# A change to a kernel

A Trainium2 kernel in Tile for eight cores. Each change is traced through the code before it is run; then its result is given, and at the end why.

## The inputs

From the reference program:

~~~python
D_MODEL = 1024
BATCH = 1
SEQ = 512
DEPTH = 1
CHUNK = 64
Q_BLOCK = 128
SB_HEADS = 8
SB_HD = 64
SB_DIM = SB_HEADS * SB_HD
ML_HEADS = 4
ML_HD = 128
ML_DIM = ML_HEADS * ML_HD
CONV_W = 4
MEM_LEN = 256
MEM_HEADS = 4
MEM_HD = 128
MEM_DIM = MEM_HEADS * MEM_HD
N_BRANCH = 3
N_KEYS = 128
N_EXPERTS = N_KEYS * N_KEYS
PEER_HEADS = 8
PEER_QDIM = 256
PEER_HALF = PEER_QDIM // 2
PEER_TOPK = 16
PEER_BLOCK = 128
EPS = 1e-6
IN_COLS = 3 * SB_DIM + 3 * ML_DIM + 2 * ML_HEADS + ML_DIM + MEM_DIM + N_BRANCH * D_MODEL
kernel_name = "hybrid_stickbreak_mlstm_memxattn_peer"
_drawn_inputs = setup_float32
def setup_float32(seed: int = 0) -> dict:
    key = jax.random.key(0)
    ks = jax.random.split(key, 26)
    def nrm(k, shape, scale):
        return jax.random.normal(k, shape, jnp.float32) * scale
    L = DEPTH
    return {
        "x": nrm(ks[0], (BATCH, SEQ, D_MODEL), 1.0),
        "mem": nrm(ks[1], (BATCH, MEM_LEN, D_MODEL), 1.0),
        "g_mix": 1.0 + nrm(ks[2], (L, D_MODEL), 0.1),
        "w_in": nrm(ks[3], (L, D_MODEL, IN_COLS), D_MODEL ** -0.5),
        "b_igate": nrm(ks[4], (L, ML_HEADS), 0.1),
        "b_fgate": 3.0 + nrm(ks[5], (L, ML_HEADS), 0.5),
        "conv_w": nrm(ks[6], (L, CONV_W, 2 * ML_DIM), 0.5),
        "conv_b": nrm(ks[7], (L, 2 * ML_DIM), 0.02),
        "ml_norm_g": 1.0 + nrm(ks[8], (L, ML_HD), 0.1),
        "mem_norm_g": 1.0 + nrm(ks[9], (L, D_MODEL), 0.1),
        "w_mem_kv": nrm(ks[10], (L, D_MODEL, 2 * MEM_DIM), D_MODEL ** -0.5),
        "q_norm_g": 1.0 + nrm(ks[11], (L, MEM_HD), 0.1),
        "k_norm_g": 1.0 + nrm(ks[12], (L, MEM_HD), 0.1),
        "w_sb_o": nrm(ks[13], (L, SB_DIM, D_MODEL), SB_DIM ** -0.5),
        "w_ml_o": nrm(ks[14], (L, ML_DIM, D_MODEL), ML_DIM ** -0.5),
        "w_mem_o": nrm(ks[15], (L, MEM_DIM, D_MODEL), MEM_DIM ** -0.5),
        "b_gate": nrm(ks[16], (L, N_BRANCH * D_MODEL), 0.1),
        "w_out": nrm(ks[17], (L, D_MODEL, D_MODEL), D_MODEL ** -0.5),
        "g_ffn": 1.0 + nrm(ks[18], (L, D_MODEL), 0.1),
        "w_peer_q": nrm(ks[19], (L, D_MODEL, PEER_HEADS * PEER_QDIM), D_MODEL ** -0.5),
        "peer_k1": nrm(ks[20], (L, PEER_HEADS, N_KEYS, PEER_HALF), PEER_HALF ** -0.5),
        "peer_k2": nrm(ks[21], (L, PEER_HEADS, N_KEYS, PEER_HALF), PEER_HALF ** -0.5),
        "peer_u": nrm(ks[22], (L, N_EXPERTS, D_MODEL), D_MODEL ** -0.5),
        "peer_v": nrm(ks[23], (L, N_EXPERTS, D_MODEL), 0.5),
    }
def setup_float32(seed=0):
    import zlib
    import numpy as np
    out = dict(_drawn_inputs(seed))
    spreads = {}
    factors = {'b_igate': 64.0, 'conv_b': 3.348, 'q_norm_g': 3.16, 'k_norm_g': 3.259}
    for name, (base, spread) in spreads.items():
        noise = np.random.default_rng([zlib.crc32(name.encode()), seed]).standard_normal(out[name].shape)
        drawn = base * np.exp(spread * noise) if base else spread * noise
        out[name] = __import__('jax').numpy.asarray(drawn.astype(out[name].dtype))
    for name, factor in factors.items():
        out[name] = (out[name] * factor).astype(out[name].dtype)
    return out
def setup_inputs():
    return {k: jnp.asarray(v).astype(jnp.bfloat16) for k, v in setup_float32(0).items()}
~~~

## The kernel

This version passes the check below. Parts that the changes do not touch are left out, as marked.

~~~python
import numpy as np
import ml_dtypes
from concourse import mybir
import concourse.bass as bass
from concourse.kernels.custom_comms.mesh import (
    tile_mesh_allgather_device,
    tile_mesh_alltoall_device,
    tile_mesh_reducescatter_device,
)
AF = mybir.ActivationFunctionType
ALU = mybir.AluOpType
AX = mybir.AxisListType
BF = mybir.dt.bfloat16
F32 = mybir.dt.float32
I32 = mybir.dt.int32
RG = [list(range(8))]
EPS = 1e-6
CAND = [(0, 1, 16, 0), (1, 1, 8, 16), (2, 2, 5, 24), (4, 4, 3, 34), (8, 8, 1, 46)]
NC_ = 54
def input_shard_spec():
    ax = ("core_a", "core_b", "hbm")
    return {"peer_u": (None, ax, None), "peer_v": (None, ax, None)}
def _tables():
    bf = ml_dtypes.bfloat16
    i = np.arange(128)
    ident = np.eye(128)
    trineg = -(i[:, None] >= i[None, :]).astype(np.float32)
    negones = -np.ones((128, 128))
    maskneg = np.where(i[:, None] >= i[None, :], -1e30, 0.0)
    iota = np.tile(i[None, :], (128, 1))
    triuneg = -(i[:, None] <= i[None, :]).astype(np.float32)
    cb = np.concatenate([ident, trineg, negones, maskneg, iota, triuneg], 1).astype(np.float32).astype(bf)
    mm = np.zeros((2, 128, 2, 32), np.float32)
    for r in range(2):
        t = 64 * np.arange(2)[:, None] + 32 * r + np.arange(32)[None, :]
        mm[r] = (t[None] >= i[:, None, None]).astype(np.float32)
    mm = mm.reshape(256, 64).astype(bf)
    sel = np.zeros((8, 128, 2, 128), np.float32)
    for c in range(8):
        sel[c, :, c // 4, :] = ident
    sel = sel.reshape(8 * 128, 256).astype(bf)
    return cb, mm, sel
def kernel(tc, ins, outs):
    nc = tc.nc
    V, A, G, T, S = nc.vector, nc.scalar, nc.gpsimd, nc.tensor, nc.sync
    cb_np, mm_np, sel_np = _tables()
    cb_d = nc.inline_tensor(cb_np, name="tab_cb")
    mm_d = nc.inline_tensor(mm_np, name="tab_mm")
    sel_d = nc.inline_tensor(sel_np, name="tab_sel")
    pid = S.partition_id()
    hid = S.snap(pid // 2)
    rid = S.snap(pid % 2)
    vp = V.partition_id()
    vh = V.snap(vp // 2)
    vr = V.snap(vp % 2)
    ap_ = A.partition_id()
    arr = A.snap(ap_ % 2)
    gp_ = G.partition_id()
    gh = G.snap(gp_ // 2)
    gr_ = G.snap(gp_ % 2)
    tp_ = T.partition_id()
    tro = T.snap((tp_ % 2) * 32)
    toff = T.snap((tp_ % 4) * 128)
    KB = 1024
    ET = mybir.EngineType
    ENG4 = {ET.PE, ET.Activation, ET.DVE, ET.SP}
    with tc.sbuf_pool(name="ar", bufs=1) as ar, tc.sbuf_pool(name="mi", bufs=1) as mi, tc.sbuf_pool(
        name="us", bufs=3
    ) as usp, tc.psum_pool(name="ps", bufs=8) as psp:
        def at(shape, off, name, dtype=BF):
            return ar.tile(shape, dtype, name=name, offset=off)
        def mt(shape, name, dtype=BF):
            return mi.tile(shape, dtype, name=name)
        def ps(shape, dtype=F32):
            return psp.tile(shape, dtype, name="ps", tag="ps")
        with tc.manual_schedule(engines=ENG4 | {ET.Pool}):
            uts = [at([128, 8, 8, 128], 32 * KB, "ut0"), None]
            P0 = 64 * KB
            x_sb = at([128, 4, 1024], P0, "x_sb")
            xna = at([128, 4132], P0 + 8 * KB, "xna")
            xnT = xna[:, 4:4100].rearrange("d (k t) -> d k t", k=8)
            xq = at([128, 8, 256], P0 + 16 * KB + 128, "xq")
            w_sbqk = at([128, 8, 128], P0 + 20 * KB + 128, "w_sbqk")
            w_nat = at([128, 8, 200], P0 + 22 * KB + 128, "w_nat")
            w_mlqk = at([128, 8, 256], P0 + 25 * KB + 512, "w_mlqk")
            w_qo = at([128, 8, 256], P0 + 29 * KB + 512, "w_qo")
            w_gate = at([128, 8, 384], P0 + 33 * KB + 512, "w_gate")
            mem_sb = at([128, 2, 1024], P0 + 40 * KB, "mem_sb")
            memT = at([128, 8, 256], P0 + 44 * KB, "memT")
            w_kv = at([128, 8, 256], P0 + 48 * KB, "w_kv")
            P1 = 116 * KB
            w_sbo = at([128, 4, 1024], P1, "w_sbo")
            w_mlo = at([128, 4, 1024], P1 + 8 * KB, "w_mlo")
            w_memo = at([128, 4, 1024], P1 + 16 * KB, "w_memo")
            cb = mt([128, 768], "cb")
            mmask = mt([128, 64], "mmask")
            sel = mt([128, 256], "sel")
            vecg = mt([8, 128], "vecg")
            vec = mt([32, 128], "vec")
            bg8 = mt([128, 8], "bg8")
            mlg = mt([128, 128], "mlg")
            win = ins["w_in"][0]
            def wsl(col, n):
                return win[:, bass.ds(col, n)].rearrange("(k p) c -> p k c", p=128)
            def rows(ap):
                return ap.rearrange("(k p) c -> p k c", p=128)
            xin = ins["x"][0]
            A.dma_start(out=cb[:, 0:128], in_=cb_d[:, 0:128])
            A.dma_start(out=vecg[:], in_=ins["g_mix"][0].rearrange("(k p) -> k p", p=128))
            for tt in range(4):
                S.dma_start(out=x_sb[:, tt, :], in_=xin[tt * 128 : (tt + 1) * 128, :])
            neghalf = mt([128, 4], "neghalf", F32)
            G.memset(neghalf[:], -0.5)
            wz = at([128, 256], 10304, "wz")
            G.memset(wz[:], 0.0)
            zz = mt([128, 128], "zz")
            G.memset(zz[:], 0.0)
            wps = ps([128, 512])
            for _ in range(11):
                T.matmul(wps[:, 0:256], lhsT=wz[:, 0:128], rhs=wz[:], start=True, stop=True)
            onesr = mt([1, 128], "onesr", F32)
            G.memset(onesr[:], 1.0)
            negtwo = mt([128, 2], "negtwo", F32)
            G.memset(negtwo[:], -2.0)
            epsc = mt([128, 2], "epsc", F32)
            G.memset(epsc[:], EPS)
            rba = mt([128, 548], "rba", F32)
            G.memset(rba[:, 0:4], 0.0)
            G.memset(xna[:, 0:4], 0.0)
            G.memset(rba[:, 516:548], 0.0)
            G.memset(xna[:, 4100:4132], 0.0)
            G.dma_start(out=vec[0:8, :], in_=ins["mem_norm_g"][0].rearrange("(k p) -> k p", p=128))
            G.dma_start(out=vec[8:16, :], in_=ins["g_ffn"][0].rearrange("(k p) -> k p", p=128))
            G.dma_start(out=vec[29:30, :], in_=ins["q_norm_g"][:, :])
            G.dma_start(out=vec[30:31, :], in_=ins["k_norm_g"][:, :])
            G.dma_start(out=vec[16:20, :], in_=ins["conv_w"][0][:, bass.ds(gh * 128, 128)])
            G.dma_start(out=vec[20:24, :], in_=ins["conv_w"][0][:, bass.ds(gh * 128 + 512, 128)])
            G.dma_start(out=vec[24:26, :], in_=ins["conv_b"][0].rearrange("(s c) -> s c", s=2)[:, bass.ds(gh * 128, 128)])
            G.dma_start(out=vec[26:29, :], in_=ins["b_gate"][0, bass.ds(gp_ * 384, 384)].rearrange("(b f) -> b f", b=3))
            identf_ = mt([128, 128], "identf", F32)
            identf = identf_[:]
            S.dma_start(out=w_sbqk[:, :, 0:64], in_=wsl(pid * 64, 64))
            S.dma_start(out=w_sbqk[:, :, 64:128], in_=wsl(pid * 64 + 512, 64))
            S.dma_start(out=cb[:, 128:768], in_=cb_d[:, 128:768])
            S.dma_start(out=w_nat[:, :, 0:64], in_=wsl(pid * 64 + 1024, 64))
            S.dma_start(out=w_nat[:, :, 64:192], in_=wsl(hid * 128 + 2560, 128))
            S.dma_start(out=w_nat[:, :, 192:200], in_=rows(win[:, 3072:3080]))
            S.dma_start(out=bg8[:, 0:4], in_=ins["b_igate"][0:1, :].to_broadcast([128, 4]))
            S.dma_start(out=bg8[:, 4:8], in_=ins["b_fgate"][0:1, :].to_broadcast([128, 4]))
            S.dma_start(out=w_mlqk[:, :, 0:128], in_=wsl(hid * 128 + 1536, 128))
            S.dma_start(out=w_mlqk[:, :, 128:256], in_=wsl(hid * 128 + 2048, 128))
            S.dma_start(out=mem_sb[:], in_=rows(ins["mem"][0]))
            wkvd = ins["w_mem_kv"][0]
            S.dma_start(out=w_kv[:, :, 0:128], in_=rows(wkvd[:, bass.ds(hid * 128, 128)]))
            S.dma_start(out=w_qo[:, :, 0:128], in_=wsl(hid * 128 + 3592, 128))
            S.dma_start(out=w_kv[:, :, 128:256], in_=rows(wkvd[:, bass.ds(hid * 128 + 512, 128)]))
            S.dma_start(out=w_qo[:, :, 128:256], in_=wsl(hid * 128 + 3080, 128))
            S.dma_start(out=mmask[:], in_=mm_d[bass.ds(rid * 128, 128), :])
            S.dma_start(out=mlg[:], in_=ins["ml_norm_g"][0:1, :].to_broadcast([128, 128]))
            S.dma_start(out=w_gate[:], in_=wsl(pid * 384 + 4104, 384))
            ident = cb[:, 0:128]
            trineg = cb[:, 128:256]
            negones = cb[:, 256:384]
            maskneg = cb[:, 384:512]
            iota_bf = cb[:, 512:640]
            triuneg = cb[:, 640:768]
            qz = at([128, 512], 4096, "qz")
            kz = at([128, 512], 5120, "kz")
            vz = at([128, 4, 128], 6144, "vz")
            vaug = at([128, 4, 129], 7168, "vaug")
            qkr = at([128, 2, 515], 8224, "qkr")
            uin = ins["peer_u"][0]
            P1 = 116 * KB
            UOFF = [32 * KB + (8 + e) * 2 * KB for e in range(8)] + [P0 + 4 * KB, P0 + 6 * KB, P0 + 16 * KB, P0 + 18 * KB, P0 + 20 * KB, P0 + 22 * KB, 24 * KB, P1]
            u_t = []
            def u_load(n):
                for _ in range(n):
                    et = len(u_t)
                    u_t.append(at([128, 1024], UOFF[et], "u_%d" % et))
                    S.dma_start(out=u_t[et][:], in_=uin[et * 128 : (et + 1) * 128, :])
            unext = [0]
            def u_step(n, engs="AV"):
                for _ in range(n):
                    et = unext[0]
                    tp = ps([128, 8, 128], BF)
                    for k in range(8):
                        T.transpose(tp[:, k, :], u_t[et][:, k * 128 : (k + 1) * 128], ident)
                    (A.copy if engs[_ % len(engs)] == "A" else V.tensor_copy)(out=uts[et // 8][:, et % 8], in_=tp[:])
                    unext[0] += 1
                    if unext[0] == 8:
                        uts[1] = at([128, 8, 8, 128], 48 * KB, "ut1")
            u_load(8)
            S.dma_start(out=w_sbo[:], in_=rows(ins["w_sb_o"][0]))
            S.dma_start(out=w_mlo[:], in_=rows(ins["w_ml_o"][0]))
            S.dma_start(out=w_memo[:], in_=rows(ins["w_mem_o"][0]))
            def rstd(out, ssq, n, cols, eps=None):
                if eps is None:
                    G.tensor_scalar(out=out, in0=ssq, scalar1=1.0 / n, scalar2=EPS, op0=ALU.mult, op1=ALU.add)
                else:
                    G.tensor_scalar(out=out, in0=ssq, scalar1=1.0 / n, scalar2=None, op0=ALU.mult)
                    G.tensor_tensor(out=out, in0=out, in1=eps, op=ALU.add)
                G.tensor_tensor(out=out, in0=out, in1=neghalf[: out.shape[0], 0:cols], op=ALU.pow)
            st = mt([128, 16], "st", F32)
            A.activation(st[:, 15:16], neghalf[:, 0:1], AF.Softplus)
            gcm_ps = ps([128, 8], BF)
            T.transpose(gcm_ps[:], vecg[:], ident[0:8, 0:8])
            gcm = mt([128, 8], "gcm", F32)
            V.tensor_copy(out=gcm[:], in_=gcm_ps[:])
            V.memset(qz[64:128, :], 0.0)
            V.memset(kz[64:128, :], 0.0)
            V.memset(vz[:], 0.0)
            junk = at([128, 1024], 0, "junk")
            junk2 = at([128, 1024], 2048, "junk2")
            xs = mt([128, 4], "xssq", F32)
            xr = mt([128, 4], "xrstd", F32)
            tps2 = [ps([128, 2, 512], BF) for _ in range(4)]
            tps = [tps2[k // 2][:, k % 2, :] for k in range(8)]
            for tt in range(4):
                if tt != 1:
                    A.activation(junk[:], x_sb[:, tt, :], AF.Square, accum_out=xs[:, tt : tt + 1])
                else:
                    V.scalar_tensor_tensor(
                        out=junk2[:], in0=x_sb[:, tt, :], scalar=1.0, in1=x_sb[:, tt, :],
                        op0=ALU.mult, op1=ALU.mult, accum_out=xs[:, tt : tt + 1],
                    )
                for k in range(8):
                    T.transpose(tps[k][:, tt * 128 : (tt + 1) * 128], x_sb[:, tt, k * 128 : (k + 1) * 128], ident)
            def xnev(k):
                if k >= 6:
                    A.activation(xnT[:, k, :], tps[k], AF.Copy, scale=gcm[:, k : k + 1])
                else:
                    V.tensor_scalar(out=xnT[:, k, :], in0=tps[k], scalar1=gcm[:, k : k + 1], scalar2=None, op0=ALU.mult)
            for k in range(8):
                xnev(k)
            for k2 in (3, 0, 1, 2):
                A.copy(
                    out=xq[:, 2 * k2 : 2 * k2 + 2, :].rearrange("d k (p j) -> d k p j", p=8),
                    in_=tps2[k2][:].rearrange("d k (p t) -> d k p t", p=8)[:, :, :, bass.ds(arr * 32, 32)],
# ... lines 239 to 248 left out
            G.memset(zrow[:], 0.0)
            diag = at([128, 2, 512], P1 + 32 * KB, "diag")
            for i, sc in enumerate((xr, xl)):
                for tt in range(4):
# ... lines 253 to 302 left out
            def halo(ap):
                return ap.rearrange("d (p t) -> d p t", p=8)[:, :, 0:35]
            def mlproj(i):
                pp_ = ps([128, 512])
                pq = pp_[:, 0:280].rearrange("d (p j) -> d p j", p=8)
                for k in range(8):
                    rhs = xnT[:, k, :] if i else halo(xna[:, 512 * k + 1 : 512 * k + 545][:, bass.ds(tro, 512)])
                    T.matmul(
                        pp_[:] if i else pq, lhsT=w_mlqk[:, k, i * 128 : (i + 1) * 128], rhs=rhs, start=k == 0, stop=k == 7
                    )
                if i:
                    V.tensor_tensor(out=qkr[:, 1, 3:515], in0=pp_[:], in1=rbx, op=ALU.mult)
                else:
                    V.tensor_tensor(out=qr, in0=pq, in1=halo(rba[:, bass.ds(vr * 32 + 1, 512)]), op=ALU.mult)
            for tt in range(2):
                A.activation(junk[:], mem_sb[:, tt, :], AF.Square, accum_out=st[:, 4 + tt : 5 + tt])
            wlo = [at([128, 8, 128], P1 + (34 + 2 * i) * KB, "wlo%d" % i) for i in range(2)]
            wfs = []
            gbs = []
            for i, (wt_, gb_) in enumerate(((w_kv, gc[:, 8:16]), (w_qo, gcm[:]))):
                wf = at([128, 8, 128], P1 + 24 * KB + i * 4 * KB, "wf%d" % i, F32)
                gb = gb_.unsqueeze(2).to_broadcast([128, 8, 128])
                wfs.append(wf)
                gbs.append(gb)
            for k2_ in range(4):
                tp = ps([128, 2, 256], BF)
                for kk in range(2):
                    k = 2 * k2_ + kk
                    for tt in range(2):
                        T.transpose(tp[:, kk, tt * 128 : (tt + 1) * 128], mem_sb[:, tt, k * 128 : (k + 1) * 128], ident)
                V.tensor_copy(out=memT[:, 2 * k2_ : 2 * k2_ + 2, :], in_=tp[:])
            nhl = mt([128, 2, 4], "nhl")
# ... lines 335 to 349 left out
            V.tensor_tensor(out=wfs[1][:], in0=w_qo[:, :, 0:128], in1=gbs[1], op=ALU.mult)
            A.copy(out=w_kv[:, :, 0:128], in_=wfs[0][:])
            A.copy(out=w_qo[:, :, 0:128], in_=wfs[1][:])
            G.tensor_tensor(out=wlo[0][:], in0=wfs[0][:], in1=w_kv[:, :, 0:128], op=ALU.subtract)
            G.tensor_tensor(out=wlo[1][:], in0=wfs[1][:], in1=w_qo[:, :, 0:128], op=ALU.subtract)
# ... lines 355 to 390 left out
            for i in (1, 0):
                n = 512 if i else 256
                cp = ps([128, n])
                cpo = cp[:] if i else cp[:].rearrange("d (p j) -> d p j", p=8)
                for j in range(4):
                    rhs = qkr[:, 1, j : j + 512] if i else qr[:, :, j : j + 32]
                    T.matmul(cpo, lhsT=dg[:, 4 * i + j, :], rhs=rhs, start=j == 0, stop=j == 3)
                A.activation(tqk[:, i, 0:n], cp[:], AF.Tanh, scale=0.5, bias=hb[:, i : i + 1])
# ... lines 399 to 446 left out
            for sb in range(4):
# ... lines 448 to 450 left out
                T.matmul(sc_[-1][:, sb % 2, o:256], lhsT=k2[:, sb * 128 : (sb + 1) * 128], rhs=q2[:, o:256], start=True, stop=True)
            gt = at([128, 8, 3, 64], P1 + 37 * KB, "gt")
            def gate(b):
                g_ps = ps([128, 512])
                for k in range(8):
                    T.matmul(g_ps[:], lhsT=w_gate[:, k, b * 128 : (b + 1) * 128], rhs=xnT[:, k, :], start=k == 0, stop=k == 7)
                return g_ps
            def gate2(b, g_ps):
                gx = at([128, 512], 26688 + (b % 2) * 1024, "gx%d" % b)
                V.tensor_tensor(out=gx[:], in0=g_ps[:], in1=rbx, op=ALU.mult)
                A.activation(
                    gt[:, :, b, :], gx[:].rearrange("d (p t) -> d p t", p=8), AF.Tanh, scale=0.5, bias=hb[:, 2 + b : 3 + b]
                )
            aT = []
            def z2(kb):
                w = 512 - 128 * kb
                z = ps([128, 512])
                T.matmul(z[:, 0:w], lhsT=kz[:, kb * 128 : (kb + 1) * 128], rhs=qz[:, kb * 128 : 512], start=True, stop=False)
                T.matmul(z[:, 0:128], lhsT=ident, rhs=maskneg, start=False, stop=False)
                T.matmul(z[:, 0:w], lhsT=trineg, rhs=sp[kb][:], start=False, stop=kb == 3)
                for jb in range(kb + 1, 4):
                    T.matmul(z[:, (jb - kb) * 128 : w], lhsT=negones, rhs=sp[jb][:], start=False, stop=jb == 3)
                a_ = at([128, w], 29248 + (0, 1024, 1792, 2304)[kb], "aT%d" % kb)
                A.activation(a_[:], z[:, 0:w], AF.Exp)
                aT.append(a_)
# ... lines 476 to 489 left out
            for tt in range(2):
                A.activation(to[:, tt, :], qo_ps[:, tt, 128:256], AF.Tanh, scale=xro[:, 2 + tt : 3 + tt])
            u_step(1, "A")
            for tt in range(2):
                T.transpose(qk2_ps[:, 0, tt * 128 : (tt + 1) * 128], qn[:, tt, :], identf)
# ... lines 495 to 539 left out
                V.tensor_scalar(out=pm[:, tt, :], in0=pm[:, tt, :], scalar1=st[:, 14 + tt : 15 + tt], scalar2=None, op0=ALU.mult)
            go = mt([128, 2, 128], "go")
            V.scalar_tensor_tensor(
                out=go[:], in0=to[:], scalar=1.0, in1=mlg[:].unsqueeze(1).to_broadcast([128, 2, 128]), op0=ALU.add, op1=ALU.mult
            )
            V.tensor_tensor(out=rr, in0=rr, in1=mls[:, 8:10], op=ALU.mult)
            yml = mt([128, 2, 128], "yml")
            for tt in range(2):
                V.scalar_tensor_tensor(out=yml[:, tt, :], in0=nmr[:, tt, 0:128], scalar=mls[:, 4 + tt : 5 + tt], in1=go[:, tt, :], op0=ALU.mult, op1=ALU.mult)
            ysend = at([128, 8, 128], P0 + 3 * KB, "ysend")
            y_ps = ps([128, 512])
            for kb in range(4):
                T.matmul(y_ps[:, kb * 128 : 512], lhsT=vz[:, kb, :], rhs=aT[kb][:], start=kb == 0, stop=kb == 3)
            A.copy(out=ysend[:, :, 64:128], in_=y_ps[:].rearrange("d (p t) -> d p t", p=8))
            pt_ps = ps([128, 2, 256], BF)
            for kt in range(2):
                for tt in range(2):
                    T.transpose(pt_ps[:, kt, tt * 128 : (tt + 1) * 128], pm[:, tt, kt * 128 : (kt + 1) * 128], ident)
            yt_ps = ps([128, 256], BF)
            for tt in range(2):
                T.transpose(yt_ps[:, tt * 128 : (tt + 1) * 128], yml[:, tt, :], ident)
            V.tensor_copy(out=ysend[:, :, 0:32], in_=yt_ps[:].rearrange("d (p t) -> d p t", p=8))
            pT = mt([128, 2, 256], "pT")
            V.tensor_copy(out=pT[:], in_=pt_ps[:])
            u_step(1, "A")
            ym_ps = ps([128, 256])
            for kt in range(2):
                T.matmul(ym_ps[:], lhsT=vm[:, kt, :], rhs=pT[:, kt, :], start=kt == 0, stop=kt == 1)
            V.tensor_copy(out=ysend[:, :, 32:64], in_=ym_ps[:].rearrange("d (p t) -> d p t", p=8))
            gate2(0, g0)
            g1 = gate(1)
            gate2(1, g1)
            for hf in range(2):
                cs = slice(256 * hf, 256 * hf + 256)
                g_ps = ps([128, 256])
                for k in range(8):
                    T.matmul(g_ps[:], lhsT=w_gate[:, k, 256:384], rhs=xnT[:, k, cs], start=k == 0, stop=k == 7)
                gx = at([128, 256], 26688 + hf * 512, "gx2%d" % hf)
                V.tensor_tensor(out=gx[:], in0=g_ps[:], in1=rbx[:, cs], op=ALU.mult)
                A.activation(
                    gt[:, 4 * hf : 4 * hf + 4, 2, :], gx[:].rearrange("d (p t) -> d p t", p=4), AF.Tanh, scale=0.5, bias=hb[:, 4:5]
                )
        with tc.manual_schedule(engines=ENG4):
            yr = mt([128, 8, 128], "yr")
            tile_mesh_alltoall_device(tc, yr[:], ysend[:], replica_groups=RG)
            gr = mt([128, 8, 192], "gr")
            tile_mesh_alltoall_device(tc, gr[:], gt[:].rearrange("d p b t -> d p (b t)"), replica_groups=RG)
            iota_i = mt([128, 128], "iota_i", I32)
            G.iota(iota_i[:], [[1, 128]], base=0, channel_multiplier=0)
            w_outs = [at([128, 4, 1024], P1 + 24 * KB, "w_out0"), at([128, 2, 1024], P1 + 32 * KB, "w_out1"), None]
            S.dma_start(out=w_outs[0][:], in_=rows(ins["w_out"][0])[:, 0:4, :])
            S.dma_start(out=w_outs[1][:], in_=rows(ins["w_out"][0])[:, 4:6, :])
            xo = at([64, 1024], 0, "xo")
            S.dma_start(out=xo[:], in_=xin[bass.ds(pid * 64, 64), :])
            keys = at([128, 2, 128], P0 + 40 * KB, "keys")
            S.dma_start(out=keys[:, 0], in_=ins["peer_k1"][0, bass.ds(pid, 1)].rearrange("h k d -> k (h d)"))
            S.dma_start(out=keys[:, 1], in_=ins["peer_k2"][0, bass.ds(pid, 1)].rearrange("h k d -> k (h d)"))
            S.dma_start(out=sel[:], in_=sel_d[bass.ds(pid * 128, 128), :])
            w_outs[2] = at([128, 2, 1024], P1 + 36 * KB, "w_out2")
            S.dma_start(out=w_outs[2][:], in_=rows(ins["w_out"][0])[:, 6:8, :])
            w_pq = at([128, 8, 256], P0, "w_pq")
            S.dma_start(out=w_pq[:], in_=rows(ins["w_peer_q"][0][:, bass.ds(pid * 256, 256)]))
            u_load(6)
            A.activation(epsc[:, 1:2], gt[:, 4, 2, 0:1], AF.Sqrt, scale=0.0, bias=epsc[:, 0:1])
            D0 = 16 * KB
            mg = at([128, 8, 64], D0, "mg", F32)
            ptmp = at([128, 8, 64], D0 + 2 * KB, "ptmp", F32)
            mgb = at([128, 8, 64], D0 + 4 * KB, "mgb")
            ysb = at([128, 4, 64], D0 + 5 * KB, "ysb")
            hT = at([128, 8, 64], D0 + 6 * KB, "hT", F32)
            hsq = at([128, 8, 64], D0 + 8 * KB, "hsq")
            h16 = at([128, 8, 64], D0 + 9 * KB, "h16")
            hn = mt([128, 8, 64], "hn")
            V.tensor_tensor(out=ysb[:], in0=yr[:, 0::2, 64:128], in1=yr[:, 1::2, 64:128], op=ALU.add)
            gr4 = gr[:].rearrange("d p (b t) -> d (p b) t", b=3)
            ops = [None] * 3
            for b in (1, 2, 0):
                o_ps = ps([128, 8, 64])
                ops[b] = o_ps
                wb = (w_sbo, w_mlo, w_memo)[b]
                for dt_ in range(8):
                    for kt in range(4):
                        if b == 0:
                            rhs = ysb[:, kt, :]
                        else:
                            rhs = yr[:, 2 * kt : 2 * kt + 2, 32 * (b - 1) : 32 * b]
                        T.matmul(o_ps[:, dt_, :], lhsT=wb[:, kt, dt_ * 128 : (dt_ + 1) * 128], rhs=rhs, start=kt == 0, stop=kt == 3)
            xoT = mt([128, 8, 64], "xoT")
            tp = ps([128, 8, 64], BF)
            for k in range(8):
                T.transpose(tp[:, k, :], xo[:, k * 128 : (k + 1) * 128], ident[0:64, 0:64])
            A.copy(out=xoT[:], in_=tp[:])
            kT = mt([128, 2, 128], "kT")
            tp = ps([128, 2, 128], BF)
            for s_ in range(2):
                T.transpose(tp[:, s_, :], keys[:, s_, :], ident)
            A.copy(out=kT[:], in_=tp[:])
            u_step(1, "A")
            pt2 = at([128, 8, 64], D0 + 12 * KB, "pt2", F32)
            h_ps = [ps([128, 4, 64]) for _ in range(2)]
            for hh in range(2):
                T.matmul(h_ps[hh][:].rearrange("p a b -> p (a b)"), lhsT=zz[:], rhs=cb[:, 128:384], start=True, stop=False)
            for hf in range(2):
                sl = slice(4 * hf, 4 * hf + 4)
                V.scalar_tensor_tensor(out=ptmp[:, sl], in0=gr4[:, 8 + 4 * hf : 12 + 4 * hf, :], scalar=1.0, in1=ops[1][:, sl], op0=ALU.add, op1=ALU.mult)
                V.scalar_tensor_tensor(out=pt2[:, sl], in0=gr4[:, 16 + 4 * hf : 20 + 4 * hf, :], scalar=1.0, in1=ops[2][:, sl], op0=ALU.add, op1=ALU.mult)
                V.scalar_tensor_tensor(out=mg[:, sl], in0=gr4[:, 4 * hf : 4 * hf + 4, :], scalar=1.0, in1=ops[0][:, sl], op0=ALU.add, op1=ALU.mult)
                V.tensor_tensor(out=ptmp[:, sl], in0=ptmp[:, sl], in1=pt2[:, sl], op=ALU.add)
                V.tensor_tensor(out=mgb[:, sl], in0=mg[:, sl], in1=ptmp[:, sl], op=ALU.add)
                for dt_ in range(8):
                    for k in range(4 * hf, 4 * hf + 4):
                        T.matmul(
                            h_ps[dt_ // 4][:, dt_ % 4, :], lhsT=(w_outs[0][:, k] if k < 4 else w_outs[k // 2 - 1][:, k % 2])[:, dt_ * 128 : (dt_ + 1) * 128], rhs=mgb[:, k, :],
                            start=False, stop=dt_ % 4 == 3 and k == 7,
                        )
                if hf == 0:
                    u_step(1, "A")
            for hh in range(2):
                sl = slice(4 * hh, 4 * hh + 4)
                V.scalar_tensor_tensor(out=hT[:, sl], in0=h_ps[hh][:], scalar=0.5, in1=xoT[:, sl], op0=ALU.mult, op1=ALU.add)
                A.activation(hsq[:, sl], hT[:, sl], AF.Square)
            u_step(2, "V")
            hg = at([128, 8, 64], D0 + 12 * KB, "hg", F32)
            for hh in range(2):
                sl = slice(4 * hh, 4 * hh + 4)
                G.tensor_tensor(out=hg[:, sl], in0=hT[:, sl], in1=gc[:, 16 + 4 * hh : 20 + 4 * hh].unsqueeze(2).to_broadcast([128, 4, 64]), op=ALU.mult)
            ss_ps = ps([128, 64])
            for k in range(8):
                T.matmul(ss_ps[:], lhsT=negones, rhs=hsq[:, k, :], start=k == 0, stop=k == 7)
            rms = mt([128, 64], "rms", F32)
            A.activation(rms[:], ss_ps[:], AF.Sqrt, scale=-1.0 / 1024, bias=epsc[:, 0:1])
            V.reciprocal(out=rms[:], in_=rms[:])
            u_step(3, "A")
            hna = [at([128, 8, 4, 64], P1 + (32 + 4 * hf) * KB, "hna%d" % hf) for hf in range(2)]
            for hf in range(2):
                sl = slice(4 * hf, 4 * hf + 4)
                V.tensor_tensor(out=hn[:, sl], in0=hg[:, sl], in1=rms[:].unsqueeze(1).to_broadcast([128, 4, 64]), op=ALU.mult)
            with tc.collective(replica_groups=RG, shared_outs=[hna[0][:], hna[1][:]], sems=2) as cc:
                for hf in range(2):
                    cc.remote_dma_broadcast_einops(
                        hna[hf][:].rearrange("d r k t -> d r (k t)"),
                        hn[:, 4 * hf : 4 * hf + 4, :].rearrange("d k t -> d (k t)"),
                        remote_sem=cc.sems[hf], repeat="R p f -> S p R f",
                    )
                for hf in range(2):
                    cc.wait_inc(cc.sems[hf], 16, acquire=[hna[hf][:]])
            V.tensor_copy(out=h16[:], in_=hT[:])
            hr = at([128, 8, 64], D0 + 10 * KB, "hr")
            tile_mesh_alltoall_device(tc, hr[:], h16[:], replica_groups=RG)
            u_load(2)
            u_step(5, "AVA")
            hnv = lambda k: hna[k // 4][:, :, k % 4, :]
            q_sb = at([128, 2, 512], D0 + 14 * KB, "q_sb")
            for side in range(2):
                q_ps = ps([128, 512])
                for k in range(8):
                    T.matmul(q_ps[:], lhsT=w_pq[:, k, side * 128 : (side + 1) * 128], rhs=hnv(k), start=k == 0, stop=k == 7)
                (A.copy if side == 0 else V.tensor_copy)(out=q_sb[:, side, :], in_=q_ps[:])
            act = at([128, 16, 512], 0, "act")
            def up(et):
                a_ps = ps([128, 512])
                for k in range(8):
                    T.matmul(a_ps[:], lhsT=uts[et // 8][:, et % 8, k, :], rhs=hnv(k), start=k == 0, stop=k == 7)
                A.activation(act[:, et, :], a_ps[:], AF.Gelu)
            pk = at([128, 2, 4, 128], D0, "pk", I32)
            v_sb = [at([128, 4, 1024], P0 + (8 + 8 * q) * KB, "v_sb%d" % q) for q in range(4)]
            vin = ins["peer_v"][0].rearrange("(e p) c -> p e c", p=128)
            for q in (2, 1, 0, 3):
                S.dma_start(out=v_sb[q][:], in_=vin[:, 4 * q : 4 * q + 4, :])
            wk = [mt([128, 128], "wk%d" % i, F32) for i in range(2)]
            top = mt([128, 2, 4, 16], "top", I32)
            def top16(srcs, dsts, n):
                for (a, b), (da, db) in zip(zip(srcs[0::2], srcs[1::2]), zip(dsts[0::2], dsts[1::2])):
                    V.max(out=da[:, 0:8], in_=a)
                    V.max(out=db[:, 0:8], in_=b)
                    V.match_replace(out=wk[0][:, 0:n], in_to_replace=da[:, 0:8], in_values=a, imm_value=-3.0e38)
                    V.match_replace(out=wk[1][:, 0:n], in_to_replace=db[:, 0:8], in_values=b, imm_value=-3.0e38)
                    V.max(out=da[:, 8:16], in_=wk[0][:, 0:n])
                    V.max(out=db[:, 8:16], in_=wk[1][:, 0:n])
            UF = 8
            for side in range(2):
                s_ps = ps([128, 4, 128])
                for tt in range(4):
                    T.matmul(s_ps[:, tt, :], lhsT=q_sb[:, side, tt * 128 : (tt + 1) * 128], rhs=kT[:, side, :], start=True, stop=True)
                V.scalar_tensor_tensor(
                    out=pk[:, side], in0=s_ps[:].bitcast(I32), scalar=-128, in1=iota_i[:].unsqueeze(1).to_broadcast([128, 4, 128]),
                    op0=ALU.bitwise_and, op1=ALU.bitwise_or,
                )
                up(side)
                if side == 1:
                    u_step(2, "A")
                top16([pk[:, side, g, :].bitcast(F32) for g in range(4)], [top[:, side, g, :].bitcast(F32) for g in range(4)], 128)
            for et in range(2, 5):
                up(et)
            tv = mt([128, 2, 4, 16], "tv", I32)
            ti = mt([128, 2, 4, 16], "ti", I32)
            V.tensor_scalar(out=tv[:], in0=top[:], scalar1=-128, scalar2=None, op0=ALU.bitwise_and)
            V.tensor_scalar(out=ti[:, 1], in0=top[:, 1], scalar1=127, scalar2=None, op0=ALU.bitwise_and)
            V.tensor_scalar(out=ti[:, 0], in0=top[:, 0], scalar1=127, scalar2=7, op0=ALU.bitwise_and, op1=ALU.logical_shift_left)
            tvf = tv[:].bitcast(F32)
            dd = mt([128, 2, 4, 16], "dd", F32)
            V.tensor_tensor(out=dd[:], in0=tvf, in1=tvf[:, :, :, 0:1].to_broadcast([128, 2, 4, 16]), op=ALU.subtract)
            off = mt([128, 4, 1], "off", F32)
            V.tensor_tensor(out=off[:], in0=dd[:, 0, :, 15:16], in1=dd[:, 1, :, 15:16], op=ALU.add)
            V.tensor_scalar(out=off[:], in0=off[:], scalar1=0.0625, scalar2=-1e-30, op0=ALU.mult, op1=ALU.add)
            V.tensor_tensor(out=dd[:, 0], in0=dd[:, 0], in1=off[:].to_broadcast([128, 4, 16]), op=ALU.add)
            cs = mt([128, 4, NC_], "cs", F32)
            ci = mt([128, 4, NC_], "ci", I32)
            for (i0, ni, nj, o) in CAND:
                shp = [128, 4, ni, nj]
                V.tensor_tensor(
                    out=cs[:, :, o : o + ni * nj].rearrange("p g (i j) -> p g i j", i=ni),
                    in0=dd[:, 0, :, i0 : i0 + ni].unsqueeze(3).to_broadcast(shp),
                    in1=dd[:, 1, :, 0:nj].unsqueeze(2).to_broadcast(shp), op=ALU.add,
                )
                V.tensor_tensor(
                    out=ci[:, :, o : o + ni * nj].rearrange("p g (i j) -> p g i j", i=ni),
                    in0=ti[:, 0, :, i0 : i0 + ni].unsqueeze(3).to_broadcast(shp),
                    in1=ti[:, 1, :, 0:nj].unsqueeze(2).to_broadcast(shp), op=ALU.bitwise_or,
                )
            ck = mt([128, 4, NC_], "ck", I32)
            V.scalar_tensor_tensor(out=ck[:], in0=cs[:].bitcast(I32), scalar=-16384, in1=ci[:], op0=ALU.bitwise_and, op1=ALU.bitwise_or)
            fin = mt([128, 4, 16], "fin", I32)
            top16([ck[:, g, :].bitcast(F32) for g in range(4)], [fin[:, g, :].bitcast(F32) for g in range(4)], NC_)
            fv = mt([128, 4, 16], "fv", I32)
            e1 = mt([128, 4, 16], "e1", I32)
            e2 = mt([128, 4, 16], "e2", I32)
            V.tensor_scalar(out=fv[:], in0=fin[:], scalar1=-16384, scalar2=None, op0=ALU.bitwise_and)
            V.tensor_scalar(out=e1[:], in0=fin[:], scalar1=7, scalar2=127, op0=ALU.logical_shift_right, op1=ALU.bitwise_and)
            V.tensor_scalar(out=e2[:], in0=fin[:], scalar1=127, scalar2=None, op0=ALU.bitwise_and)
            x3 = mt([128, 4, 2, 3, 16], "x3")
            for b in range(2):
                V.tensor_copy(out=x3[:, :, b, 0, :], in_=e1[:])
                V.tensor_copy(out=x3[:, :, b, 1, :], in_=e2[:])
            fvf = fv[:].bitcast(F32)
            gd = mt([128, 4, 16], "gd", F32)
            V.tensor_tensor(out=gd[:], in0=fvf, in1=fvf[:, :, 0:1].to_broadcast([128, 4, 16]), op=ALU.subtract)
            th = mt([128, 4, 16], "th", F32)
            A.activation(th[:], gd[:], AF.Tanh, scale=0.5)
            for et in range(5, UF):
                up(et)
            V.tensor_scalar(out=gd[:], in0=th[:], scalar1=-1.0, scalar2=1.0, op0=ALU.mult, op1=ALU.add)
            V.reciprocal(out=gd[:], in_=gd[:])
            V.scalar_tensor_tensor(out=gd[:], in0=th[:], scalar=1.0, in1=gd[:], op0=ALU.add, op1=ALU.mult)
            gs = mt([128, 4], "gs", F32)
            V.tensor_reduce(out=gs[:], in_=gd[:], axis=AX.X, op=ALU.add)
            V.reciprocal(out=gs[:], in_=gs[:])
            for b in range(2):
                V.tensor_tensor(out=x3[:, :, b, 2, :], in0=gd[:], in1=gs[:].unsqueeze(2).to_broadcast([128, 4, 16]), op=ALU.mult)
            x3r = mt([128, 8, 48], "x3r")
            tile_mesh_alltoall_device(tc, x3r[:], x3[:].rearrange("p g b i k -> p (g b) (i k)"), replica_groups=RG)
            hrp = mt([128, 4, 128], "hrp")
            V.tensor_copy(
# ... lines 793 to 801 left out
            NP = 4
            gsn = [at([128, 8, 16, 16], P1 + a * 4 * KB, "gsn%d" % a) for a in range(NP)]
            grv = [at([128, 8, 256], P1 + (16 + 4 * a) * KB, "grv%d" % a) for a in range(NP)]
            def onehot(a, j4):
                gp = ps([128, 4, 128])
                t0 = 16 * a + 4 * j4
                oh1 = usp.tile([128, 4, 128], BF, name="oh1")
                oh2 = usp.tile([128, 4, 128], BF, name="oh2")
# ... lines 810 to 813 left out
                for j in range(4):
# ... lines 815 to 819 left out
                    T.matmul(gp[:, j, :], lhsT=oh2[:, j, :], rhs=oh1[:, j, :], start=True, stop=True)
                A.copy(out=gsn[a][:, :, :, 4 * j4 : 4 * j4 + 4].rearrange("p s l t -> p t (s l)"), in_=gp[:])
            def gsend(a):
                tile_mesh_alltoall_device(tc, grv[a][:], gsn[a][:].rearrange("p s l t -> p s (l t)"), replica_groups=RG)
            aws = [at([128, 16, 128], P0 + (0, 4, 40, 44)[a] * KB, "aw%d" % a) for a in range(NP)]
            def awm(a, e0=0, e1=16):
                for et in range(e0, e1):
                    V.tensor_tensor(
                        out=aws[a][:, et, :].rearrange("e (p j) -> e p j", p=8),
                        in0=act[:, et, :].rearrange("e (p b j) -> e p b j", p=8, b=NP)[:, :, a, :],
                        in1=grv[a][:].rearrange("e r (l j) -> e r l j", l=16)[:, :, et, :], op=ALU.mult,
                    )
# ... lines 832 to 834 left out
            def vmm(a, et, accs, dhs=(0, 1)):
                for dh in dhs:
                    T.matmul(
                        accs[dh][:], lhsT=aws[a][:, et, :], rhs=v_sb[et // 4][:, et % 4, dh * 512 : (dh + 1) * 512], start=et == 0, stop=et == 15,
                    )
                    if et == 0:
                        T.matmul(
                            accs[dh][:, bass.ds(toff, 128)], lhsT=hrp[:, a, :], rhs=sel[:, dh * 128 : (dh + 1) * 128], start=False, stop=False,
                        )
            def vfin(a, accs, dhs=(0, 1)):
                for dh in dhs:
                    if len(dhs) == 2:
                        (A.copy if dh == 0 else V.tensor_copy)(out=obs[:, a, dh * 512 : (dh + 1) * 512], in_=accs[dh][:])
                    else:
                        A.copy(out=obs[:, a, dh * 512 : dh * 512 + 256], in_=accs[dh][:, 0:256])
                        V.tensor_copy(out=obs[:, a, dh * 512 + 256 : dh * 512 + 512], in_=accs[dh][:, 256:512])
            def reduce(a0, n, c0=0, w=1024):
                rs = mt([128, n, w // 8], "rs%d_%d" % (a0, c0))
                tile_mesh_reducescatter_device(tc, rs[:], obs[:, a0 : a0 + n, c0 : c0 + w], "R p t (S f) -> S p t f", replica_groups=RG)
                return rs
            def gather(a0, n, rs, c0=0, w=1024):
                fo = fos[:, a0 : a0 + n, c0 : c0 + w].rearrange("p t (r f) -> p t r f", r=8)
                tile_mesh_allgather_device(tc, fo, rs[:], "R p t f -> S p t R f", replica_groups=RG)
                for a in range(a0, a0 + n):
                    S.dma_start(
                        out=outv.rearrange("(p b j) d -> p b j d", p=8, b=NP)[:, a, :, c0 : c0 + w],
                        in_=fos[:, a, c0 : c0 + w],
                    )
# ... lines 863 to 904 left out
~~~

## The check

Each version is built for the chip and then run in the instruction-level simulator with its race detector on. The run must end, and the outputs must be finite and agree with the reference within bounds. A version can fail by a data race, a semaphore race, a deadlock, NaN or inf, wrong values, a read of memory that it has not written, or a refusal by the build. The simulator fills memory that was never written with NaN and refuses most reads of bytes that still belong to an earlier tile. Tile gives a tile its slot at its first write; tiles of one tag take their slots in the order in which the code first writes them, while other ready work may be reordered; a deadlock over slots is found when the kernel is built.

## Change 1, to the kernel above

~~~diff
--- before.py
+++ after.py
@@ -58,9 +58,6 @@
     gp_ = G.partition_id()
     gh = G.snap(gp_ // 2)
     gr_ = G.snap(gp_ % 2)
-    tp_ = T.partition_id()
-    tro = T.snap((tp_ % 2) * 32)
-    toff = T.snap((tp_ % 4) * 128)
     KB = 1024
     ET = mybir.EngineType
     ENG4 = {ET.PE, ET.Activation, ET.DVE, ET.SP}
@@ -118,6 +115,9 @@
             wps = ps([128, 512])
             for _ in range(11):
                 T.matmul(wps[:, 0:256], lhsT=wz[:, 0:128], rhs=wz[:], start=True, stop=True)
+            tp_ = T.partition_id()
+            tro = T.snap((tp_ % 2) * 32)
+            toff = T.snap((tp_ % 4) * 128)
             onesr = mt([1, 128], "onesr", F32)
             G.memset(onesr[:], 1.0)
             negtwo = mt([128, 2], "negtwo", F32)
@@ -171,7 +171,7 @@
             qkr = at([128, 2, 515], 8224, "qkr")
             uin = ins["peer_u"][0]
             P1 = 116 * KB
-            UOFF = [32 * KB + (8 + e) * 2 * KB for e in range(8)] + [P0 + 4 * KB, P0 + 6 * KB, P0 + 16 * KB, P0 + 18 * KB, P0 + 20 * KB, P0 + 22 * KB, 24 * KB, P1]
+            UOFF = [32 * KB + (8 + e) * 2 * KB for e in range(8)] + [P0 + 4 * KB, P0 + 6 * KB, P0 + 16 * KB, P0 + 18 * KB, P0 + 20 * KB, P0 + 22 * KB, P1, 24 * KB]
             u_t = []
             def u_load(n):
                 for _ in range(n):
@@ -599,7 +599,7 @@
             S.dma_start(out=w_outs[2][:], in_=rows(ins["w_out"][0])[:, 6:8, :])
             w_pq = at([128, 8, 256], P0, "w_pq")
             S.dma_start(out=w_pq[:], in_=rows(ins["w_peer_q"][0][:, bass.ds(pid * 256, 256)]))
-            u_load(6)
+            u_load(7)
             A.activation(epsc[:, 1:2], gt[:, 4, 2, 0:1], AF.Sqrt, scale=0.0, bias=epsc[:, 0:1])
             D0 = 16 * KB
             mg = at([128, 8, 64], D0, "mg", F32)
@@ -686,15 +686,17 @@
             V.tensor_copy(out=h16[:], in_=hT[:])
             hr = at([128, 8, 64], D0 + 10 * KB, "hr")
             tile_mesh_alltoall_device(tc, hr[:], h16[:], replica_groups=RG)
-            u_load(2)
-            u_step(5, "AVA")
+            u_load(1)
+            u_step(6, "AVA")
             hnv = lambda k: hna[k // 4][:, :, k % 4, :]
             q_sb = at([128, 2, 512], D0 + 14 * KB, "q_sb")
+            q_ps = [ps([128, 512]) for _ in range(2)]
+            for kk in range(2):
+                for side in range(2):
+                    for k in range(4 * kk, 4 * kk + 4):
+                        T.matmul(q_ps[side][:], lhsT=w_pq[:, k, side * 128 : (side + 1) * 128], rhs=hnv(k), start=k == 0, stop=k == 7)
             for side in range(2):
-                q_ps = ps([128, 512])
-                for k in range(8):
-                    T.matmul(q_ps[:], lhsT=w_pq[:, k, side * 128 : (side + 1) * 128], rhs=hnv(k), start=k == 0, stop=k == 7)
-                (A.copy if side == 0 else V.tensor_copy)(out=q_sb[:, side, :], in_=q_ps[:])
+                (A.copy if side == 0 else V.tensor_copy)(out=q_sb[:, side, :], in_=q_ps[side][:])
             act = at([128, 16, 512], 0, "act")
             def up(et):
                 a_ps = ps([128, 512])
@@ -727,7 +729,7 @@
                 )
                 up(side)
                 if side == 1:
-                    u_step(2, "A")
+                    u_step(1, "A")
                 top16([pk[:, side, g, :].bitcast(F32) for g in range(4)], [top[:, side, g, :].bitcast(F32) for g in range(4)], 128)
             for et in range(2, 5):
                 up(et)
~~~

### Trace

1. Hunks in order.
   - The three `T` register lines (`tp_`, `tro`, `toff`) move from before the pools to after the eleven warm-up matmuls, inside the first `tc.manual_schedule`.
   - `UOFF` entries 14 and 15 swap: `u_14` now takes P1 (116 KiB), `u_15` takes 24 KiB.
   - `u_load(6)` becomes `u_load(7)`, before the branch-output matmuls.
   - `u_load(2)` becomes `u_load(1)`; `u_step(5, "AVA")` becomes `u_step(6, "AVA")`.
   - The query projection holds two `ps` tiles, and its k loop is split into halves with the sides inside.
   - `u_step(2, "A")` at side 1 becomes `u_step(1, "A")`.

2. Register move: is either name used before it is bound? The block up to the warm-up uses `pid`, `hid`, `gh`, `gp_` and `ident` source data, but neither `tro` nor `toff`. The warm-up matmul is `T.matmul(wps[:, 0:256], lhsT=wz[:, 0:128], rhs=wz[:], ...)`, with constant indices. The first printed use of `tro` is in `mlproj`, `halo(xna[...][:, bass.ds(tro, 512)])`, and `toff` is used in `vmm`. Both come later, and both belong to matmuls on the same engine that holds the registers.

3. Does the move make the values conditional or stale? The code around it is straight-line; the `for _ in range(11)` is a Python loop that has ended. The values go through `T.snap`, as before. PE is in `engines=ENG4 | {ET.Pool}`, so the PE order is the written one and the register work lands before `mlproj`. For core 3, `tro` = 32 and `toff` = 384, as before. The Trainium skill does not say how `partition_id` is fetched; nothing printed makes its place matter to the value.

4. Counting loads and transposes. The first `u_load(8)` gives `u_0`..`u_7`; 8 + 7 + 1 = 16, so all entries of `UOFF` are used once. The printed `u_step` calls before the changed one are 1, 1 (first block), then 1, 1, 2, 3, which is 9. The old ending was 9 + 5 + 2 = 16; the new one is 9 + 6 + 1 = 16. `uts` has 2 × 8 slots and sixteen is what it needs. The printed calls alone reach sixteen, in agreement with `len(UOFF)`.

5. Is each `u_t` loaded before its transpose? The six steps take et = 9, 10, 11, 12, 13, 14. `u_14` is the seventh tile of `u_load(7)`, so it exists. The last step takes et = 15, loaded by `u_load(1)` before it. Index 14 goes to `uts[1][:, 6]`, 15 to `uts[1][:, 7]`. The switch to `uts[1]` still happens when `unext[0]` reaches 8, within `u_step(3, "A")` (et = 6, 7, 8). The "AVA" pattern over six trips gives A, V, A, A, V, A, and both engines may read the PSUM source and write bf16 SBUF.

6. `u_14` at P1 is the serious placement. It is `at([128, 1024], ...)` in bf16, 2 KiB, covering P1..P1+2 KiB. `w_sbo` covers P1..P1+8 KiB, so the bytes are `w_sbo[:, 0, :]`, the kt = 0 weights. The load now stands before `for b in (1, 2, 0)`, whose b = 0 trip reads `wb[:, kt, dt_ * 128 : ...]` from `w_sbo`. Does the DMA overwrite weights that are still to be read?

7. Tile makes a release for each tile that depends on all its accessors, later-written ones included. The release of `w_sbo` therefore depends on the 32 matmuls of b = 0, and the first write of `u_14` must wait for it. The printed code contains the same form elsewhere: `w_outs[2]` at P1+36..40 KiB is loaded before `A.activation(epsc[:, 1:2], gt[:, 4, 2, 0:1], ...)`, although `gt` lies at P1+37..40 KiB. In that form the DMA must also wait for a reader written after it. So the overlap turns into a wait on the SP queue rather than an overwrite.

8. Can that wait close a cycle? SP stops at `u_14` until PE finishes b = 0. PE needs `w_sbo`, `w_mlo` and `w_memo`, loaded in the first block; `yr`, whose exchange is written before; and `ysb`, which VectorE makes from `yr`. The PSUM slots `ops` need are freed by earlier evacuations. Everything on SP that those need stands before `u_14`. `w_outs`, `xo`, `keys`, `sel` and `w_pq` also precede it, as do `u_8`..`u_13`.
   Cross-core: every core reaches the `yr` exchange before its `u_14`, so no peer waits on a load that is stalled. The next SP instruction printed is `u_15`, and the collective for `hna` consumes `hn`, far downstream of b = 0 on the same core. No edge runs from SP past `u_14` back to b = 0.

9. After its wait, `u_14` is read by the last trip of `u_step(6)`. The next tile at P1 is `gsn[0]`, written much later by `onehot`, after those transposes on PE; its first write waits for the release of `u_14`. `hna` starts at P1+32 KiB and does not touch it.

10. `u_15` at 24 KiB covers 24..26 KiB: `hsq` (D0+8 KiB = 24..25) and `h16` (25..26). The load stands after the `h16` exchange, exactly where the old `u_14` at 24 KiB was loaded. `hsq` was last read by the `ss_ps` matmuls, and `h16` by `tile_mesh_alltoall_device(tc, hr[:], h16[:], ...)`; the release covers both. `hr` begins at 26 KiB, `hg` at 28, `q_sb` at 30, and `pk` spans 16..20, all clear. Its reader, the single `u_step(1, "A")` at side 1, sits where the old code read this address too.

11. Projection: two tiles of [128, 512] F32, one 2 KiB bank each, both open together. Order on PE is side 0 k 0..3, side 1 k 0..3, side 0 k 4..7, side 1 k 4..7. Does side 1's start flag clear side 0's partial sum? The Trainium skill's page on PSUM limits a first matmul's clear to the bank that holds the output. Live tiles have separate slots, so the groups stay apart. k = 0 starts each, and k = 7 stops each after eight additions.

12. Slot order: `q_ps[0]` is written first, then `q_ps[1]`, matching the order of the `ps` calls. With eight slots, the six `tp` tiles before them are drained by copies that need only those transposes and `uts` room. The copies of `q_ps` follow all sixteen matmuls, A for side 0 and V for side 1, each reading its own bank after its own stop. PE requires neither copy before it can finish the sixteen. The scores `s_ps` then read `q_sb`, written by those copies.

13. `hnv(k)` picks `hna[0]` for k = 0..3 and `hna[1]` for k = 4..7, so the first half needs only the first arrival. `cc.wait_inc(cc.sems[hf], 16, acquire=[hna[hf][:]])` is unchanged for both halves and written before. Semaphore counts stay the same.

14. Weighing: no printed line gives a lost weight, an unloaded tile or a cycle. The riskiest new access is the `u_14` DMA into `w_sbo[:, 0, :]` ahead of its readers in program order; the release that depends on all accessors closes it, and the SP stall it causes waits only on earlier work. A smaller residue is the register code inside the manual schedule. The forecast is a pass.

Verdict before the run: it passes the check (chance of passing: 84 in 100).

### Result

The version passed the check.

## Why change 1 passed

A near version deadlocked:

~~~text
concourse.bass_interp.DeadlockException: Deadlock detected!
Tile hsq_882 (needed by I-1101, InstActivation from kernel.py::660) is waiting for a slot of tag 'offset=24576 bytes=1024 bufs=1 align_bytes=32' of pool 'ar' (bufs=1); live tiles on the bytes of that tag's free slots: u_14_874.
Tile v_sb1_1274 (needed by I-1278, InstDMACopy from kernel.py::710) is waiting for a slot of tag 'offset=81920 bytes=8192 bufs=1 align_bytes=32' of pool 'ar' (bufs=1); live tiles on the bytes of that tag's free slots: u_10_866, u_11_868, u_12_870, u_13_872.
If tiles on the same bytes must be live at the same time, give one of them other bytes, for example with offset= or a larger ring window.
[cut]
~~~

From that version to this one:

~~~diff
--- before.py
+++ after.py
@@ -172,5 +172,5 @@
             uin = ins["peer_u"][0]
             P1 = 116 * KB
-            UOFF = [32 * KB + (8 + e) * 2 * KB for e in range(8)] + [P0 + 4 * KB, P0 + 6 * KB, P0 + 16 * KB, P0 + 18 * KB, P0 + 20 * KB, P0 + 22 * KB, 24 * KB, P1]
+            UOFF = [32 * KB + (8 + e) * 2 * KB for e in range(8)] + [P0 + 4 * KB, P0 + 6 * KB, P0 + 16 * KB, P0 + 18 * KB, P0 + 20 * KB, P0 + 22 * KB, P1, 24 * KB]
             u_t = []
             def u_load(n):
~~~

The move that could most easily have broken the build is the load of `u_14` ahead of the output matmuls, because a tile holds its bytes until its last reader. `u_load(7)` now writes `u_14` early, while its only reader is the last trip of `u_step(6, "AVA")`.

In the near version `u_14` sat at `24 * KB`. `hsq` (D0 + 8 KB, byte 24576) is first written between those two points. `hsq` needed the release of `u_14`; that needed the transposes; the transposes stand on PE, in a manual schedule, behind the `ss_ps` matmuls, which read `hsq`. The message names the first link: `hsq_882` waits, `u_14_874` is live. `v_sb1` waiting for `u_10` to `u_13` likely follows, since their transposes are in the same blocked `u_step(6)`.

The line `P1, 24 * KB]` breaks the cycle. At P1, `u_14` needs only the release of `w_sbo`, whose last readers, the b = 0 matmuls, need nothing from `u_14`. The next printed tile there, `gsn[0]`, is written after the transposes. `u_15` takes 24 KB, loaded by `u_load(1)` after the uses of `hsq` and `h16`.

The rule, that a tile gets its bytes only when the tile on them is released, comes from the message and from Tile's slot handling.

On a chip. No chip run of this version is shown, and a pass in the simulator leaves that open.

The trace in hindsight. Steps 6 to 10 decided it: they followed `u_14` onto the bytes of `w_sbo`, found no edge back from SP to b = 0, and placed `u_15` after `hsq` and `h16`.

Two steps are false. Step 2 lists `pid`, `hid`, `gh` and `gp_` as used in the block up to the warm-up; apart from the snap lines that derive values from `pid` and `gp_`, their first printed uses come after it, which changes nothing for `tro` and `toff`. Step 14 says the stall "waits only on earlier work"; the release of `w_sbo` needs the 32 matmuls of b = 0, which are written after `u_load(7)`. Step 8 holds the true reason: those matmuls need nothing behind `u_14` on SP.

The counts 9 + 6 + 1 = 16 and et 9 to 14 recount correctly. The pass settles the step 14 doubt about register code inside the manual schedule. Where `mlproj` is called, and what other tiles use these bytes, lies in lines left out.

To carry over. When a load into a fixed offset is moved earlier, list every tile first written on those bytes between the load and its last reader; if that reader stands, in a manual schedule, behind work on its engine that needs such a tile, the build deadlocks.
